# A change to a kernel

A Trainium2 kernel in raw Bass. Each change is traced through the code before it is run; then its result is given, and at the end why.

## The inputs

From the reference program:

~~~python
D_MODEL = 1024
BATCH = 1
SEQ = 128
DEPTH = 2
DEC_BATCH = 1
DEC_SEQ = 1024
PAST_LEN = 128
GRID_W = 64
N_EVEN = (DEPTH + 1) // 2
N_ODD = DEPTH // 2
ATT_WIDTH = D_MODEL // 2
POOL_WIDTH = D_MODEL - ATT_WIDTH
ATT_HEADS = 4
ATT_DH = ATT_WIDTH // (2 * ATT_HEADS)
ATT_DV = 2 * ATT_DH
Q_BLOCK = 128
ROPE_BASE = 10000.0
POOL_WINDOWS = (2, 4, 8, 16)
POOL_GROUP = POOL_WIDTH // len(POOL_WINDOWS)
GLA_HEADS = 4
GLA_DK_TOTAL = D_MODEL // 2
GLA_DV_TOTAL = D_MODEL
GLA_DK = GLA_DK_TOTAL // GLA_HEADS
GLA_DV = GLA_DV_TOTAL // GLA_HEADS
GATE_RANK = 16
GATE_TEMP = 16.0
CHUNK = 64
ODD_IN = 2 * GLA_DK_TOTAL + 2 * GLA_DV_TOTAL + 2 * GATE_RANK
FFN_HIDDEN = ((8 * D_MODEL + 3 * 256 - 1) // (3 * 256)) * 256
EPS = 1e-6
kernel_name = "hybrid_diffattn_pool_gla_prefix_dit_step"
F32 = jnp.float32
_drawn_inputs = setup_inputs
def setup_inputs(seed: int = 0) -> dict:
    key = jax.random.key(seed)
    ks = jax.random.split(key, 32)
    def nrm(k, shape, scale):
        return jax.random.normal(k, shape, F32) * scale
    D = D_MODEL
    return {
        "x_prompt": nrm(ks[0], (BATCH, SEQ, D), 1.0),
        "x_sample": nrm(ks[1], (DEC_BATCH, DEC_SEQ, D), 1.0),
        "c": nrm(ks[2], (DEC_BATCH, D), 1.0),
        "cache_attn_k": nrm(ks[3], (DEC_BATCH, N_EVEN, PAST_LEN, ATT_HEADS, 2, ATT_DH), 1.0),
        "cache_attn_v": nrm(ks[4], (DEC_BATCH, N_EVEN, PAST_LEN, ATT_HEADS, ATT_DV), 1.0),
        "state_gla": nrm(ks[5], (DEC_BATCH, N_ODD, 2, GLA_HEADS, GLA_DK, GLA_DV), 0.5),
        "c_ctx": nrm(ks[6], (D,), 1.0),
        "norm1_g": 1.0 + nrm(ks[7], (DEPTH, D), 0.05),
        "norm2_g": 1.0 + nrm(ks[8], (DEPTH, D), 0.05),
        "w_mod": nrm(ks[9], (DEPTH, D, 6 * D), 0.5 * D ** -0.5),
        "b_mod": nrm(ks[10], (DEPTH, 6 * D), 0.02),
        "w_in_even": nrm(ks[11], (N_EVEN, D, 3 * ATT_WIDTH + POOL_WIDTH), D ** -0.5),
        "lam_params": nrm(ks[12], (N_EVEN, 4, ATT_DH), 0.1),
        "subln_g": 1.0 + nrm(ks[13], (N_EVEN, ATT_WIDTH), 0.05),
        "w_pool": nrm(ks[14], (N_EVEN, len(POOL_WINDOWS), POOL_GROUP, POOL_GROUP), POOL_GROUP ** -0.5),
        "pool_scale": 1.0 + nrm(ks[15], (N_EVEN, POOL_WIDTH), 0.1),
        "w_out_even": nrm(ks[16], (N_EVEN, D, D), D ** -0.5),
        "w_in_odd": nrm(ks[17], (N_ODD, D, ODD_IN), D ** -0.5),
        "w_gate_up": nrm(ks[18], (N_ODD, 2, GATE_RANK, GLA_DK_TOTAL), GATE_RANK ** -0.5),
        "b_gate": nrm(ks[19], (N_ODD, 2, GLA_DK_TOTAL), 0.1),
        "gla_norm_g": 1.0 + nrm(ks[20], (N_ODD, GLA_DV_TOTAL), 0.05),
        "w_out_odd": nrm(ks[21], (N_ODD, GLA_DV_TOTAL, D), GLA_DV_TOTAL ** -0.5),
        "w_ffn_in": nrm(ks[22], (DEPTH, D, 2 * FFN_HIDDEN), D ** -0.5),
        "w_ffn_out": nrm(ks[23], (DEPTH, FFN_HIDDEN, D), FFN_HIDDEN ** -0.5),
        "final_g": 1.0 + nrm(ks[24], (D,), 0.05),
    }
def setup_inputs(seed=0):
    import zlib
    import numpy as np
    out = dict(_drawn_inputs(seed))
    spreads = {}
    factors = {'cache_attn_k': 5.096,
     'cache_attn_v': 4.338,
     'state_gla': 8.0,
     'lam_params': 3.79,
     'subln_g': 3.496,
     'pool_scale': 2.696,
     'gla_norm_g': 5.919,
     'norm2_g': 2.883}
    for name, (base, spread) in spreads.items():
        noise = np.random.default_rng([zlib.crc32(name.encode()), seed]).standard_normal(out[name].shape)
        drawn = base * np.exp(spread * noise) if base else spread * noise
        out[name] = jnp.asarray(drawn.astype(out[name].dtype))
    for name, factor in factors.items():
        out[name] = (out[name] * factor).astype(out[name].dtype)
    return out
~~~

## The kernel

This version passes the check below. Parts that the changes do not touch are left out, as marked.

~~~python
from contextlib import ExitStack
import concourse.bass as bass
from concourse import mybir
F32 = mybir.dt.float32
F32R = mybir.dt.float32r
U32 = mybir.dt.uint32
ALU = mybir.AluOpType
ACT = mybir.ActivationFunctionType
AX_X = mybir.AxisListType.X
P = 128
D = 1024
KT = D // P
# ... lines 13 to 15 left out
NC = 3
CW = T // NC
# ... lines 18 to 31 left out
PADW = PAD + CTX + 2 * PAD + LAT + PAD
# ... lines 33 to 43 left out
def build(nc, inp, out):
    base = (nc.sbuf_base + 63) // 64 * 64
    def at(name, shape, dtype, offset):
        return nc.alloc_sbuf_tensor_at(name, shape, dtype, offset=base + offset)
    XB = 4 * KT * T
    C0 = 6656
    HH0, HL0, X0, W0 = C0, C0 + XB, C0 + 2 * XB, C0 + 3 * XB
# ... lines 51 to 62 left out
    ones = const("ones", [P, P])
# ... lines 64 to 114 left out
    def scale_columns(dve, n):
        kind = (SCALE1, SCALE2)[n % 2]
        dve.scalar_tensor_tensor(out=amod[:, n], in0=mod[:, n // 2, kind * KT:(kind + 1) * KT, :], scalar=1.0,
                                 in1=gnorm[:, n].unsqueeze(2).broadcast_to([P, KT, 2]), op0=ALU.add, op1=ALU.mult)
    mod_flat = mod[:].rearrange("p l m v -> p (l m) v")
    bmod_flat = bmod[:].rearrange("p l m -> p (l m)")
    class ModulationBeside:
        def __init__(self, sem, k, ps, offset, small, m0, tiles, scales=(), junk=None):
            self.m0, self.tiles, self.scales = m0, tiles, scales
            self.wmt = [at(f"wmt{k}_{j}", [P, D], F32, offset + j * 4 * D) for j in range(2)]
            self.silu_row = at(f"silu_row{k}", [P, 2, D], F32, offset + 8 * D)
            self.acc = at(f"macc{k}", [P, 4, 2], F32, small)
            assert tiles % 4 == 0 and max(small + 32, offset + 16 * D) <= END
            self.row_in, self.row_silu = sem("row_in"), sem("row_silu")
            self.wmt_in, self.wmt_used = [sem(f"wmt_in{j}") for j in range(2)], sem("wmt_used")
            self.mod_taken = sem("mod_taken")
            if ps is None:
                self.unused = at(f"munused{k}", [P, D], F32, junk)[:]
            else:
                self.unused = ps[:, 6:8].rearrange("p b n -> p (b n)")
# ... lines 135 to 143 left out
        def multiply(self, dve, n):
# ... lines 145 to 154 left out
            if n % 4 == 3:
                group = slice(self.m0 + n - 3, self.m0 + n + 1)
                dve.wait_ge(self.wmt_used, 2 * n + 2)
                dve.tensor_tensor(mod_flat[:, group], self.acc[:], bmod_flat[:, group].unsqueeze(2).broadcast_to([P, 4, 2]),
                                  ALU.add).then_inc(self.mod_taken, 1)
        def finish(self, dve):
            if self.scales:
                dve.wait_ge(self.mod_taken, self.tiles // 4)
            for n in self.scales:
                scale_columns(dve, n)
    def product(pe, acc, w_hi, w_lo, in_hi, in_lo, first, last, resumed=False):
        pe.matmul(acc, w_hi, in_hi, start=first, stop=False, skip_group_check=resumed)
# ... lines 167 to 178 stand in the diff
            added = 0
            self.place, self.adds = {}, {}
            for e, (ft, c) in enumerate(order):
                if c in self.adds:
                    added += 1
                self.adds[c] = added
                self.place[ft, c] = (e, None if self.first(ft, c) else added - 1)
        def first(self, ft, c):
# ... lines 187 to 195 stand in the diff
            if a is None or (ft, c) in self.order[len(self.order) - self.direct:]:
                return
# ... lines 198 to 204 stand in the diff
            mm = pe.matmul(bank, ones[:], self.stat[:, c], start=True, stop=not direct)
# ... lines 206 to 212 stand in the diff
            self.power(act, c)
        def logarithm(self, act, c, bank):
            act.wait_ge(self.averaged, c + 1)
            act.activation(self.stat[:, c], bank, ACT.Ln, bias=eps[:], scale=1.0 / D).then_inc(self.logged, 1)
        def power(self, act, c):
            act.wait_ge(self.logged, c + 1)
            act.activation(self.stat[:, c], self.stat[:, c], ACT.Exp, scale=-0.5).then_inc(self.rooted, 1)
        def scale(self, dve, c, kk):
            if kk == 0:
                dve.wait_ge(self.rooted, c + 1)
            for cols, v in pieces[c]:
                loc = slice(cols.start - c * CW, cols.stop - c * CW)
                last = dve.scalar_tensor_tensor(out=hl_f32[:, kk, cols], in0=x[:, kk, cols], scalar=amod[:, self.n, kk, v:v + 1],
                                                in1=self.stat[:, c, loc], op0=ALU.mult, op1=ALU.mult)
            last.then_inc(self.scaled, 1)
        def high_part(self, act, c, kk):
            act.wait_ge(self.scaled, KT * c + kk + 1)
            for cols, v in pieces[c]:
                last = act.activation(hh[:, kk, cols], hl_f32[:, kk, cols], ACT.Identity,
                                      bias=mod[:, self.layer, self.shift * KT + kk, v:v + 1])
            last.then_inc(self.high, 1)
        def low_part(self, dve, c, kk):
            dve.wait_ge(self.high, KT * c + kk + 1)
            for cols, v in pieces[c]:
                last = dve.scalar_tensor_tensor(out=hl[:, kk, cols], in0=hl_f32[:, kk, cols],
                                                scalar=mod[:, self.layer, self.shift * KT + kk, v:v + 1],
                                                in1=hh[:, kk, cols].bitcast(F32), op0=ALU.add, op1=ALU.subtract)
            last.then_inc(self.low, 1)
        def scale_final(self, dve, c, kk):
            if kk == 0:
                dve.wait_ge(self.rooted, c + 1)
            dve.scalar_tensor_tensor(out=hl_f32[:, kk, cs[c]], in0=x[:, kk, cs[c]], scalar=gnorm[:, self.n, kk:kk + 1],
                                     in1=self.stat[:, c], op0=ALU.mult, op1=ALU.mult).then_inc(self.scaled, 1)
# ... lines 246 to 253 left out
    class FirstGlaHead:
        def __init__(self):
            TB = 4 * T
            self.q_t = at("first_q_t", [P, 2, T], F32, W0 + 16 * TB)
            self.qk = at("first_qk", [P, 2, T], F32, W0 + 18 * TB)
            self.k_t = at("first_k_t", [P, 2, T], F32, W0 + 2 * TB)
            self.decay = at("first_decay", [P, 2, NCHUNK], F32, W0 + 20 * TB + 16 * P)
# ... lines 261 to 265 left out
        def load(self, sp):
            for dst, j, done in ((self.q_t, 6, self.sums_in), (self.qk, 0, self.qk_in)):
                sp.dma_start(dst[:], gla_dram[j:j + 2].rearrange("m p t -> p m t")).then_inc(done, 16)
# ... lines 269 to 290 left out
    class OddProjection:
# ... lines 292 to 298 left out
        def __init__(self, sem, k, ps, w_dram, ffn):
            self.ps, self.w_dram, self.ffn, self.norm = ps, w_dram, ffn, None
            WB = 4 * D
            o = W0
            self.raw = [at(f"oraw{k}_{j}", [P, D], F32, o + j * WB) for j in range(2)]
            self.ex_raw = at(f"exraw{k}", [P, KT * DH], F32, o + 2 * WB)
            self.ex_hi = at(f"exhi{k}", [P, KT, DH], F32R, o + 2 * WB + 4 * KT * DH)
            self.ex_lo = at(f"exlo{k}", [P, KT, DH], F32R, o + 2 * WB + 8 * KT * DH)
            self.whi = at(f"owhi{k}", [P, self.NB, KT, P], F32R, W0 + 6 * WB)
            self.wlo = at(f"owlo{k}", [P, self.NB, KT, P], F32R, W0 + 10 * WB)
            o = W0 + 14 * WB
            self.turn = at(f"turn{k}", [P, 2, T], F32, o)
            self.turn_flat = self.turn[:].rearrange("p j t -> p (j t)")
            self.gd = at(f"gd{k}", [DH, T], F32, o + 8 * T)
            self.up = at(f"up{k}", [48, HEADS, P], F32, o + 12 * T)
            assert 12 * T + 4 * HEADS * P <= 4 * WB
            o = W0 + 18 * WB
            self.mods = ModulationBeside(lambda name: sem("odd_" + name), f"{k}_odd", None, o, o + 20 * D, 8 * KT, 24, (3,), junk=o + 16 * D)
            self.z = at(f"z{k}", [P, 2, T], F32, X0)
            self.soft = at(f"soft{k}", [P, 2, T], F32, X0 + 8 * T)
            self.decay_sum = at(f"decay_sum{k}", [P, 2, T], F32, X0 + 16 * T)
            self.scan_mask = at(f"scan_mask{k}", [P, T], F32, X0 + 24 * T)
            self.w_in = [sem(f"ow_in{j}") for j in range(2)]
            self.w_high, self.w_low, self.used_part = sem("ow_high"), sem("ow_low"), sem("used_part")
            self.copied, self.silu_out = sem("copied"), sem("silu_out")
            self.tile_out, self.sums_out = [sem(f"tile_out{j}") for j in range(2)], sem("sums_out")
            self.extra_in, self.extra_high_done, self.extra_low_done = sem("extra_in"), sem("extra_high"), sem("extra_low")
            self.extra_mm, self.extra_out = sem("extra_mm"), sem("extra_out")
            self.up_in, self.mask_in, self.spilled = sem("up_in"), sem("mask_in"), sem("spilled")
            self.z_done, self.z_out = sem("z_done"), sem("z_out")
            self.soft_step, self.gate_sum, self.scanned = sem("soft_step"), sem("gate_sum"), sem("scanned")
            self.head = first_gla_head
            self.head.begin(sem)
# ... lines 332 to 344 left out
        def sync(self, sp):
# ... lines 346 to 377 left out
            for c in range(NC):
                sp.wait_ge(self.ffn["added"], self.ffn["before_last"] + KT * (c + 1))
# ... lines 380 to 424 left out
        def scalar(self, act):
# ... lines 426 to 435 left out
            def softplus(h):
# ... lines 437 to 442 left out
                act.activation(self.soft[:], self.soft[:], ACT.Ln, bias=ones[:, 0:1]).then_inc(self.soft_step, 1)
# ... lines 444 to 480 left out
        def tensor(self, pe, mean_bank):
# ... lines 482 to 491 left out
            def first_pair():
                pe.wait_ge(self.extra_low_done, 1)
                pe.wait_ge(self.ffn["added"], self.ffn["before_last"] + NC * KT)
# ... lines 495 to 551 left out
        def vector(self, dve):
            def gate_sums(h):
# ... lines 554 to 560 left out
                dve.tensor_tensor_scan(self.decay_sum[:, 0], self.scan_mask[:], self.z[:, 0], 0.0, ALU.mult,
                                       ALU.add).then_inc(self.scanned, 1)
                dve.tensor_tensor_scan(self.decay_sum[:, 1, ::-1], self.scan_mask[:], self.z[:, 1, ::-1], 0.0, ALU.mult,
                                       ALU.add).then_inc(self.scanned, 1)
# ... lines 565 to 609 left out
    class OutWeights:
        place = (0, 1, 2, 1, 2, 0, 1, 2)
        tile_ahead = {3: 1, 4: 2, 5: 0, 6: 3, 7: 4}
        def __init__(self, name, w_dram, raw_off, first_off, over_raw_in=False):
            self.over_raw_in = over_raw_in
            def sem(what):
                semaphores.append(nc.alloc_semaphore(f"{name}_{what}"))
                return semaphores[-1]
            WB = 4 * D
            self.w_dram = w_dram
            self.raw = [at(f"{name}_raw{j}", [P, D], F32, raw_off + j * WB) for j in range(2)]
            off = [first_off, W0 + 18 * WB, W0 + 20 * WB]
            self.whi = [at(f"{name}_whi{j}", [P, KT, P], F32R, off[j]) for j in range(3)]
            self.wlo = [at(f"{name}_wlo{j}", [P, KT, P], F32R, off[j] + WB) for j in range(3)]
            self.w_in, self.w_high, self.w_low = [sem(f"w_in{j}") for j in range(2)], sem("w_high"), sem("w_low")
# ... lines 625 to 639 left out
    class LastHead:
# ... lines 641 to 644 left out
        def __init__(self, o_tok, esum, ss, rinv, oscale, half):
            self.o_tok, self.esum, self.ss, self.rinv, self.oscale, self.half = o_tok, esum, ss, rinv, oscale, half
            self.blocks = (range(0, 4), range(4, 8), range(8, 9))
# ... lines 648 to 651 left out
        def bank(self, b):
# ... lines 653 to 655 left out
        def scales(self, pool):
# ... lines 657 to 661 left out
            pool.tensor_scalar(self.oscale, self.oscale, 1.0 / P, EPS, ALU.mult, ALU.add).then_inc(self.scale_step, 1)
# ... lines 663 to 671 left out
        def turn(self, pe, b):
# ... lines 673 to 676 left out
            for j, t in enumerate(self.blocks[b]):
                mm = pe.transpose(self.bank(b)[:, j * P:(j + 1) * P], self.o_tok[:, t], ident[:])
            mm.then_inc(self.turned, 1)
        def high(self, act, b):
            act.wait_ge(self.turned, b + 1)
            act.activation(o_hi[HEADS - 1][:, self.cols(b)], self.bank(b), ACT.Copy,
                           scale=subg[:, HEADS - 1:HEADS]).then_inc(self.o_high, 1)
        def low(self, dve, b):
            dve.wait_ge(self.o_high, b + 1)
            dve.scalar_tensor_tensor(out=o_lo[HEADS - 1][:, self.cols(b)], in0=self.bank(b), scalar=subg[:, HEADS - 1:HEADS],
# ... lines 687 to 698 left out
    class LastGlaHead:
# ... lines 700 to 704 left out
        def __init__(self, o_tok, ss, rstd, half):
            self.o_tok, self.ss, self.rstd, self.half = o_tok, ss, rstd, half
            self.blocks = (range(0, 4), range(4, 8), range(8, 9))
# ... lines 708 to 714 left out
        def scales(self, pool):
            pool.tensor_scalar(self.rstd, self.ss, DK_SCALE * DK_SCALE / (2 * P), EPS, ALU.mult, ALU.add).then_inc(self.rooted, 1)
# ... lines 717 to 720 left out
        def turn(self, pe, b):
            j, blocks, cols, bank = self.part(b)
# ... lines 723 to 726 left out
            for i, t in enumerate(blocks):
                mm = pe.transpose(bank[:, i * P:(i + 1) * P], self.o_tok[:, t, j * P:(j + 1) * P], ident[:])
            mm.then_inc(self.turned, 1)
        def finish(self, dve, b):
            j, blocks, cols, bank = self.part(b)
            tile = self.first + j
            dve.wait_ge(self.turned, b + 1)
            dve.scalar_tensor_tensor(out=hl_f32[:, tile, cols], in0=bank, scalar=vnorm[:, tile:tile + 1],
                                     in1=hh_f32[:, tile, cols], op0=ALU.mult, op1=ALU.mult).then_inc(self.finished, 1)
        def high(self, act, b):
            j, blocks, cols, bank = self.part(b)
            act.wait_ge(self.finished, b + 1)
            act.activation(hh[:, self.first + j, cols], hl_f32[:, self.first + j, cols], ACT.Copy).then_inc(self.o_high, 1)
        def low(self, dve, b):
            j, blocks, cols, bank = self.part(b)
# ... lines 742 to 756 left out
    def trunk(layer, weights, residual, in_hi, in_lo, first_mod, MODS, scales=(), odd=None, result=None, pending=None):
        s, sem, ps, k = stage()
        N = FFN_PAIRS
        LAST = KT - 2
        with s:
            WB = 4 * D
            raw_in = at(f"raw_in{k}", [P, 2, 2 * D], F32, W0)
            wi_hi = at(f"wi_hi{k}", [P, 2, 2, KT, P], F32R, W0 + 6 * WB)
            wi_lo = at(f"wi_lo{k}", [P, 2, 2, KT, P], F32R, W0 + 10 * WB)
            wo_hi = at(f"wo_hi{k}", [P, 2, 2, KT // 2, P], F32R, W0 + 14 * WB)
            wo_lo = at(f"wo_lo{k}", [P, 2, 2, KT // 2, P], F32R, W0 + 16 * WB)
            wo_raw = at(f"wo_raw{k}", [P, 2, 2, KT // 2, P], F32, W0 + 16 * WB)
            s_hi = at(f"s_hi{k}", [P, 4, KT // 2, P], F32R, W0 + 2 * WB)
            s_lo = at(f"s_lo{k}", [P, 4, KT // 2, P], F32R, W0 + 4 * WB)
            s_raw = at(f"s_raw{k}", [P, 4, KT // 2, P], F32, W0 + 4 * WB)
            o = W0 + 18 * WB
            hid = at(f"hid{k}", [P, 2, NC, CW], F32, o)
            homes = ([o + 8 * T + 4 * CW * j for j in range(8)] + [W0 + 8 * WB + 4 * CW * j for j in range(5)]
                     + [W0 + 12 * WB + 4 * CW * j for j in range(5)])
# ... lines 776 to 780 left out
            order = [(m, c) for m in range(LAST) for c in range(NC)] + [(m, c) for c in range(NC) for m in (LAST, LAST + 1)]
            norm = Seam(sem, k, "mid", W0 + 4 * WB, order, 2 * layer + 1, layer, SHIFT2)
            mods = ModulationBeside(sem, k, None, W0 + 14 * WB, o + 4 * WB, first_mod, MODS, scales, junk=W0 + (10 if weights.over_raw_in else 2) * WB)
            MOD_AHEAD = pending.mods_ahead if pending is not None else 0
            place = {v: e for e, v in enumerate(order)}
# ... lines 786 to 789 left out
            if pending is not None:
                pending.begin(lambda name: sem("pending_" + name), ps)
            late = pending.late if pending is not None else ()
# ... lines 793 to 814 left out
            wsum, tsum = sem("wsum"), sem("tsum")
            made, silu_done, hid_done, fac_high, fac_low = sem("made"), sem("silu_done"), sem("hid_done"), sem("fac_high"), sem("fac_low")
            out_acc, added = sem("out_acc"), sem("added")
            f_in, f_out = inp["w_ffn_in"][layer], inp["w_ffn_out"][layer]
            L = N - 1
            BL = N_ITEMS * L
            closing = [(ft, c) for c in range(NC) for ft in range(KT)]
            end_bank = [ps[:, b, 0:CW] for b in (4, 0, 5)]
            x_final = lambda c, ft: BL + KT * c + ft + 1
            y_out = sem("y_out")
            if odd is not None:
                odd = OddProjection(sem, k, ps, odd, dict(win_low=win_low, made=made, out_acc=out_acc, added=added, before_last=BL))
# ... lines 827 to 833 stand in the diff
                def stream(g):
                    sp.dma_start(x[:, 2 * g:2 * g + 2], residual[:, 2 * g:2 * g + 2]).then_inc(x_in[g], 16)
                def load_in(i, t):
                    if weights.over_raw_in and isinstance(i, int):
                        if t == 0:
                            sp.wait_ge(weights.w_low, KT)
                        else:
                            sp.wait_ge(multiplied, NC * LAST)
                    sp.dma_start(raw_in[:, t], f_in[t]).then_inc(first_in[t], 16)
                def load_unit(i, t, ab):
                    wait(sp, win_low, i, 4, 2 * t + ab - 1)
# ... lines 845 to 855 left out
                if pending is None:
# ... lines 857 to 886 left out
                if odd is not None:
                    odd.sync(sp)
                    return
                for c in range(NC):
                    for g in range(KT // 2):
                        sp.wait_ge(tail.scaled, KT * c + 2 * g + 2)
# ... lines 893 to 895 left out
            def _(act):
# ... lines 897 to 923 left out
                def silu(i, n, t, c, bank):
                    wait(act, made, i, 12, bank[0] + 1)
                    if n == 0:
                        wait(act, fac_low, i, 9, 0)
                    act.activation(hid[:, t, c], ps[:, bank[0] % 4, 0:CW], ACT.Silu).then_inc(silu_done, 1)
# ... lines 929 to 947 left out
                def square_final(c, ft):
                    act.wait_ge(added, x_final(c, ft))
                    tail.square(act, ft, c)
# ... lines 951 to 969 left out
                if pending is None:
# ... lines 971 to 973 left out
                if pending is not None:
# ... lines 975 to 977 left out
                if pending is not None:
# ... lines 979 to 991 left out
                norm.root(act, 0, mean_bank[0])
# ... lines 993 to 998 left out
                norm.root(act, 1, mean_bank[1])
# ... lines 1000 to 1002 left out
                norm.root(act, 2, mean_bank[2])
# ... lines 1004 to 1028 left out
                if odd is not None:
                    odd.extra_high(act)
# ... lines 1031 to 1033 left out
                tail.root(act, 0, end_bank[0])
                silu(L, 5, 1, 2, (10,))
                if odd is not None:
                    for kk in range(4):
                        tail.high_part(act, 0, kk)
                    tail.high_part(act, 0, 4)
                    plain_high(5)
                    tail.high_part(act, 0, 5)
                    square_final(1, 0)
                    square_final(1, 1)
                    tail.high_part(act, 0, 6)
                    square_final(1, 2)
                    tail.high_part(act, 0, 7)
                    for ft in range(3, KT):
                        square_final(1, ft)
                    odd.cast(act, 0)
                    odd.cast(act, 1)
                    for ft in range(4):
                        square_final(2, ft)
                    tail.root(act, 1, end_bank[1])
                    for ft in range(4, KT):
                        square_final(2, ft)
                    for kk in range(KT):
                        tail.high_part(act, 1, kk)
                        if kk == 4:
                            tail.root(act, 2, end_bank[2])
                    for kk in range(KT):
                        tail.high_part(act, 2, kk)
                    odd.scalar(act)
                    return
# ... lines 1064 to 1075 stand in the diff
                def split_in(t):
                    pool.wait_ge(win_high, 2 * t + 2)
                    pool.tensor_tensor(wi_lo[:, t].rearrange("p a k n -> p (a k n)"), raw_in[:, t],
                                       wi_hi[:, t].rearrange("p a k n -> p (a k n)").bitcast(F32), ALU.subtract).then_inc(win_low, 2)
                def split_unit(i, t, ab):
                    wait(pool, win_high, i, 4, 2 * t + ab + 1)
                    pool.tensor_tensor(wi_lo[:, 0, ab].rearrange("p k n -> p (k n)"), raw_in[:, 0, ab * D:(ab + 1) * D],
                                       wi_hi[:, 0, ab].rearrange("p k n -> p (k n)").bitcast(F32), ALU.subtract).then_inc(win_low, 1)
                def split_out(i):
                    wait(pool, wout_high, i, 2, 1)
                    wait(pool, wsum, i, 4, 4)
                    pool.tensor_tensor(wo_lo[:].rearrange("p t h k n -> p (t h k n)"), wo_raw[:].rearrange("p t h k n -> p (t h k n)"),
# ... lines 1088 to 1101 left out
                if pending is not None:
# ... lines 1103 to 1129 left out
                if odd is not None:
                    odd.extra_low(pool)
                for c in range(2):
                    for ft in range(KT):
                        tail.total(pool, ft, c)
                if odd is not None:
                    odd.split(pool, 0)
                for ft in range(KT):
                    tail.total(pool, ft, 2)
                if odd is not None:
                    odd.split(pool, 1)
                if odd is not None:
                    odd.gpsimd(pool)
            @block.tensor
            def _(pe):
                def tile(m, c, kks=range(KT)):
# ... lines 1146 to 1148 left out
                    for kk in kks:
                        mm = product(pe, bank_at(m, c), weights.hi(m)[:, kk], weights.lo(m)[:, kk], in_hi(kk, cs[c]), in_lo(kk, cs[c]),
                                     kk == 0, kk == kks[-1] and kks is not early)
                    if kks is not early:
# ... lines 1153 to 1160 left out
                def item(i, e):
                    what, m, bank, ft, c = items[e]
                    acc = ps[:, bank, 0:CW]
# ... lines 1164 to 1166 left out
                    wait(pe, added, i, N_ITEMS, before_in_bank(e))
# ... lines 1168 to 1181 left out
                def hidden(i, n, beside=(), order=blocks):
                    t, ab, c = order[n]
# ... lines 1184 to 1191 left out
                    elif n == 11 and order is last_blocks:
# ... lines 1193 to 1205 left out
                def contract(c, fts=range(KT)):
                    pe.wait_ge(fac_low, 9 * L + (4, 5, 6)[c])
                    pe.wait_ge(wout_low, 2 * L + 1)
                    for ft in fts:
                        pe.wait_ge(added, BL + (max(0, KT * c + ft - 3)))
                        for t in range(2):
                            f = plain_fac[t, c]
                            mm = product(pe, ps[:, 4 + ft % 4, 0:CW], wo_hi[:, t, ft // 4, ft % 4], wo_lo[:, t, ft // 4, ft % 4],
                                         fac_hi[f][:], fac_lo[f][:], t == 0, t == 1)
                        mm.then_inc(out_acc, 1)
# ... lines 1216 to 1223 left out
                if pending is not None:
# ... lines 1225 to 1234 left out
                for m in range(2 if pending is not None else 0, LAST):
# ... lines 1236 to 1264 left out
                body(1)
                with pe.Fori(2, L) as i:
                    body(i)
                for n, beside in enumerate(portions(CLOSING)):
                    hidden(L, n, beside)
                for n in range(6, 9):
                    hidden(L, n, order=last_blocks)
                contract(0)
                hidden(L, 9, order=last_blocks)
                tail.mean(pe, 0, end_bank[0])
                for n in (10, 11):
# ... lines 1276 to 1288 stand in the diff
                def evict(m, c):
                    dve.wait_ge(multiplied, place[m, c] + 1)
                    dve.wait_ge(x_in[m // 2], 16)
                    for cols, v in pieces[c]:
                        loc = slice(cols.start - c * CW, cols.stop - c * CW)
                        last = dve.scalar_tensor_tensor(out=x[:, m, cols], in0=bank_at(m, c)[:, loc],
                                                        scalar=mod[:, layer, GATE1 * KT + m, v:v + 1], in1=x[:, m, cols],
                                                        op0=ALU.mult, op1=ALU.add)
                    last.then_inc(taken, 1)
                def gate(i, n, t, c, block):
                    wait(dve, silu_done, i, 6, n + 1)
                    wait(dve, made, i, 12, block + 1)
                    dve.tensor_tensor(hid[:, t, c], ps[:, block % 4, 0:CW], hid[:, t, c], ALU.mult).then_inc(hid_done, 1)
                def add_into(ft, c, bank):
                    for cols, v in pieces[c]:
                        loc = slice(cols.start - c * CW, cols.stop - c * CW)
                        last = dve.scalar_tensor_tensor(
                            out=x[:, ft, cols], in0=ps[:, bank, loc],
                            scalar=mod[:, layer, GATE2 * KT + ft, v:v + 1], in1=x[:, ft, cols],
                            op0=ALU.mult, op1=ALU.add)
                    last.then_inc(added, 1)
                def add(i, e):
                    what, m, bank, ft, c = items[e]
                    wait(dve, out_acc, i, N_ITEMS, e + 1)
                    if before_in_x(e) is not None:
                        wait(dve, added, i, N_ITEMS, before_in_x(e))
                    add_into(ft, c, bank)
                def plain_add(c, fts=range(KT)):
                    for ft in fts:
                        dve.wait_ge(out_acc, BL + KT * c + ft + 1)
                        add_into(ft, c, 4 + ft % 4)
                def weight_sums(i):
# ... lines 1321 to 1323 left out
                    dve.tensor_tensor(s[0], a21, a22, ALU.add).then_inc(wsum, 1)
# ... lines 1325 to 1350 left out
                def late_factors(i):
                    hidden_sum(i, 4, hid[:, 1, 2], hid[:, 0, 2], ALU.subtract)
                    hidden_sum(i, 2, fac_raw[4][:], hid[:, 0, 1], ALU.add)
# ... lines 1354 to 1356 left out
                def portions(i, counts):
                    a = 0
                    for n, count in enumerate(counts):
                        for e in range(a, a + count):
                            add(i - 1, e)
# ... lines 1362 to 1374 left out
                if pending is not None:
# ... lines 1376 to 1412 left out
                plain_add(0)
                gate(L, 4, 1, 1, 9)
                plain_low(4)
                if odd is not None:
                    tail.through(dve, 0, 0, 4)
                    gate(L, 5, 1, 2, 11)
                    tail.through(dve, 0, 4, 7)
                    plain_low(5)
                    tail.through(dve, 0, 7, 8)
                    plain_add(1, range(0, 3))
                    tail.through(dve, 0, 8, 9)
                    plain_add(1, range(3, 6))
                    tail.through(dve, 0, 9, KT + 2)
                    plain_add(1, range(6, KT))
                    plain_add(2)
                    odd.vector(dve)
                    return
                for kk in range(4):
                    tail.scale_final(dve, 0, kk)
                gate(L, 5, 1, 2, 11)
                plain_low(5)
                plain_add(1, range(0, 4))
# ... lines 1435 to 1443 stand in the diff
        KALL = T + CTX
        UN = NT
        UNITS = HEADS * UN
        KB = NT
        with s:
            set0 = P0_OFF
            o = w_off
            cv = at(f"cv{k}", [P, HEADS, P], F32, o)
            wp = at(f"wp{k}", [P, HEADS, P], F32, o + 2048)
            o += 4096
            turned_q = at(f"turned_q{k}", [P, LAT], F32, o)
# ... lines 1455 to 1525 left out
            def _(sp):
                def turn_heads(src, dst, done):
                    for b in range(8):
                        to, of = slice(16 * b, 16 * b + 16), slice(16 * (b ^ 1), 16 * (b ^ 1) + 16)
                        sp.dma_start(dst[to, :], src[of, lat]).then_inc(done, 16)
# ... lines 1531 to 1533 left out
                for dst, src in ((cos, inp["c_cos"]), (sin, inp["c_sin"])):
                    sp.dma_start(dst[:], src).then_inc(trig_in, 16)
# ... lines 1536 to 1547 left out
            def _(dve):
# ... lines 1549 to 1559 left out
                def rope_sum(h, n):
                    src, t = (q_of, k_of)[n](h), (turned_q, turned_k)[n]
                    dve.wait_ge(rope_part, 4 * (h - 1) + 2 * n + 2)
                    dve.tensor_tensor(src[:, lat], src[:, lat], t[:], ALU.add).then_inc(roped, 1)
                def combine(n):
# ... lines 1565 to 1572 left out
                    dve.scalar_tensor_tensor(out=prob[0][r][:, 0:w], in0=prob[1][r][:, 0:w], scalar=w1[:, r:r + 1],
                                             in1=prob[0][r][:, 0:w], op0=ALU.mult, op1=ALU.add).then_inc(combined, 1)
# ... lines 1575 to 1611 left out
            def _(act):
# ... lines 1613 to 1642 left out
                def exps(n):
# ... lines 1644 to 1646 left out
                    for a in range(2):
                        act.wait_ge(maxed, 2 * n + a + 1)
                        dst, src = prob[a][r], ps[:, 3 * a:3 * a + 3, 0:CW]
                        if u == 0:
                            act.activation(dst[:, 0:CTX], ps[:, 3 * a, 0:CTX], ACT.Exp, bias=nmax[:, r, a:a + 1],
                                           accum_out=esum[:, h % 2, a, u:u + 1]).then_inc(exped, 1)
                        else:
                            act.activation(dst[:].rearrange("p (b n) -> p b n", b=NC), src, ACT.Exp, bias=nmax[:, r, a:a + 1],
# ... lines 1655 to 1710 left out
            def _(pool):
# ... lines 1712 to 1720 left out
                def scales(h):
# ... lines 1722 to 1728 left out
                    pool.tensor_scalar(oscale[:, r], oscale[:, r], 1.0 / P, EPS, ALU.mult, ALU.add).then_inc(final_step, 1)
# ... lines 1730 to 1846 left out
    def opening(w_dram, result, w_off):
        s, sem, ps, k = stage()
# ... lines 1849 to 1851 left out
        with s:
# ... lines 1853 to 1863 left out
            stat = at(f"stat{k}", [P, T], F32, o)
            even = at(f"even{k}", [P, T], F32, o + 4 * T)
            odd = [stat, at(f"odd{k}", [P, T], F32, o + 8 * T)]
# ... lines 1867 to 1880 left out
            squared, summed, averaged, logged, rooted = (sem("squared"), sem("summed"), sem("averaged"), sem("logged"),
# ... lines 1882 to 1900 left out
            def _(sp):
# ... lines 1902 to 1925 left out
                for p in range(PAIRS):
# ... lines 1927 to 1933 left out
                    if p == 2:
                        sp.wait_ge(rows_done, GROUPS)
                        for dst, src in ((cos, inp["c_cos"]), (sin, inp["c_sin"])):
                            sp.dma_start(dst[:], src).then_inc(trig_in, 16)
# ... lines 1938 to 1946 left out
            def _(act):
# ... lines 1948 to 1965 left out
                for g in range(GROUPS):
                    act.wait_ge(x_in[g], 16)
                    if g:
                        act.wait_ge(summed, g)
                    act.activation(even[:], x[:, 2 * g], ACT.Square).then_inc(squared, 1)
                act.wait_ge(cleared, 3)
                act.activation(silu_c[:, 0, 0:1], ones[:, 0:1], ACT.Ln)
                act.wait_ge(averaged, GROUPS)
                act.activation(stat[:].rearrange("p (b n) -> p b n", b=NC), ps[:, 0:NC, 0:CW], ACT.Ln, bias=eps[:],
                               scale=1.0 / D).then_inc(logged, 1)
                act.wait_ge(logged, 1)
                act.activation(stat[:], stat[:], ACT.Exp, scale=-0.5).then_inc(rooted, 1)
# ... lines 1978 to 1993 left out
            def _(pool):
                pool.memset(silu_pad[:], 0.0).then_inc(cleared, 1)
                pool.memset(ones[:], 1.0).then_inc(cleared, 1)
# ... lines 1997 to 2014 left out
                def double(g, b):
                    src, dst, n = win[0 if b == 0 else 1 + (b - 1) % 2], win[1 + b % 2], PADW + 1 - (2 << b)
                    then(pool.tensor_tensor(dst[:, 0:n], src[:, 0:n], src[:, 1 << b:n + (1 << b)], ALU.add))
# ... lines 2018 to 2041 left out
            def _(pe):
# ... lines 2043 to 2074 left out
                for g in range(GROUPS):
                    pe.wait_ge(summed, g + 1)
                    for c in range(NC):
                        mm = pe.matmul(ps[:, c, 0:CW], ones[:], odd[g % 2][:, cs[c]], start=g == 0, stop=g == GROUPS - 1)
# ... lines 2079 to 2102 left out
            def _(dve):
                def total(g):
# ... lines 2105 to 2107 left out
                    dve.tensor_tensor(odd[g % 2][:], x[:, 2 * g + 1], x[:, 2 * g + 1], ALU.mult).then_inc(own_squared, 1)
                    dve.wait_ge(squared, g + 1)
                    dve.wait_ge(own_squared, g + 1)
                    dve.tensor_tensor(odd[g % 2][:], odd[g % 2][:], even[:], ALU.add).then_inc(summed, 1)
                def modulation_of(g):
                    dve.wait_ge(mod_done, g + 1)
                    tiles = slice(2 * g, 2 * g + 2)
                    dve.tensor_tensor(kinds(mod[:, 0, 0:2 * KT])[:, :, tiles],
                                      ps[:, 7, 8 * g:8 * g + 8].rearrange("p (a m v) -> p a m v", a=2, v=2),
                                      bmod[:, 0, 0:2 * KT].rearrange("p (a m) -> p a m", a=2)[:, :, tiles].unsqueeze(3).broadcast_to([P, 2, 2, 2]),
                                      ALU.add).then_inc(modulated, 1)
                    dve.wait_ge(modulated, 2 * g + 1)
                    dve.scalar_tensor_tensor(out=amod[:, 0, tiles], in0=mod[:, 0, SCALE1 * KT + 2 * g:SCALE1 * KT + 2 * g + 2], scalar=1.0,
                                             in1=gnorm[:, 0, tiles].unsqueeze(2).broadcast_to([P, 2, 2]), op0=ALU.add,
# ... lines 2122 to 2135 left out
                def scale(kk):
                    for cols, v in ((slice(0, CTX), 0), (slice(CTX, T), 1)):
                        last = dve.scalar_tensor_tensor(out=hl_f32[:, kk, cols], in0=x[:, kk, cols], scalar=amod[:, 0, kk, v:v + 1],
                                                        in1=stat[:, cols], op0=ALU.mult, op1=ALU.mult)
                    last.then_inc(scaled, 1)
                def low_part(kk):
                    dve.wait_ge(high, kk + 1)
                    for cols, v in ((slice(0, CTX), 0), (slice(CTX, T), 1)):
                        last = dve.scalar_tensor_tensor(out=hl[:, kk, cols], in0=hl_f32[:, kk, cols],
                                                        scalar=mod[:, 0, SHIFT1 * KT + kk, v:v + 1], in1=hh[:, kk, cols].bitcast(F32),
                                                        op0=ALU.add, op1=ALU.subtract)
                    last.then_inc(low, 1)
                def rope(n):
# ... lines 2149 to 2161 left out
                    dve.tensor_tensor(src[:, lat], src[:, lat], turned[:], ALU.add).then_inc(roped, 1)
# ... lines 2163 to 2165 left out
                dve.tensor_reduce(sgn[:], rot_t[:], AX_X, ALU.add, negate=True)
                dve.tensor_reduce(pick[:], ident[:].rearrange("p (q n) -> p n q", n=32)[:, 0:2], AX_X, ALU.add).then_inc(picked, 1)
# ... lines 2168 to 2189 left out
                dve.tensor_reduce(lamw[:, 0:2], lamp[:, 0:3:2], AX_X, ALU.add).then_inc(lam_step, 1)
                dve.tensor_scalar(subg[:], subg[:], 1.0 - LAM_INIT, None, ALU.mult)
                for p in range(PAIRS):
# ... lines 2193 to 2196 left out
                    if p == 0:
# ... lines 2198 to 2200 left out
                        dve.tensor_scalar(neglam[:], lamw[:, 4:5], -LAM_INIT, None, ALU.add)
                mods.finish(dve)
    def gla(weights, first_head):
        s, sem, ps, k = stage()
        TB = 4 * T
        OC = 2 * P
        NPAIR = NCHUNK // 2
        KVS = 2 * NPAIR
        with s:
# ... lines 2210 to 2246 left out
            for n in range(KVS):
# ... lines 2248 to 2255 left out
                for src, m, dst in todo:
                    group.append((d, src, m, dst, latest[d]))
                    count += 1
                    latest[d] = count
                    made.setdefault((d, dst), count)
# ... lines 2261 to 2338 left out
            def _(act):
# ... lines 2340 to 2364 left out
                def out_of_psum(h, t):
                    n = NT * h + o_place[t]
                    src, dst = ps[:, 6 + n % 2, 0:OC], o_tok[h % 2][:, t]
# ... lines 2368 to 2371 left out
                    act.activation(dst, src, ACT.Square, accum_out=ss[h % 2][:, t:t + 1]).then_inc(squared, 1)
                    act.wait_ge(squared, n + 1)
                    act.activation(dst, src, ACT.Copy).then_inc(o_out, 1)
# ... lines 2375 to 2402 left out
            def _(pool):
# ... lines 2404 to 2413 left out
                def root(h):
                    n = 4 * h
                    pool.wait_ge(squared, NT * (h + 1))
                    need(pool, normed, NT * h)
                    pool.tensor_scalar(rstd[:], ss[h % 2][:], DK_SCALE * DK_SCALE / OC, EPS, ALU.mult, ALU.add).then_inc(rooted, 1)
                    pool.wait_ge(rooted, n + 1)
                    pool.tensor_tensor(rstd[:], rstd[:], half[:], ALU.pow).then_inc(rooted, 1)
                    pool.wait_ge(rooted, n + 2)
                    pool.tensor_scalar(rstd[:], rstd[:], DK_SCALE, None, ALU.mult).then_inc(rooted, 2)
# ... lines 2423 to 2429 left out
                for h in range(HEADS):
                    if h + 1 < HEADS:
                        keys(h + 1, 0)
                    if h >= 1:
                        root(h - 1)
# ... lines 2435 to 2443 left out
            def _(dve):
# ... lines 2445 to 2448 left out
                def scores_out(h, r):
# ... lines 2450 to 2452 left out
                    dst = a_t[h % 2][:, blocks.start:blocks.stop]
                    dve.wait_ge(a_done, ROUNDS * h + r + 1)
                    if d == 0:
                        if r == 0:
                            need(dve, o_done, NT * (h - 1))
                        dve.tensor_tensor(dst, src, twice.broadcast_to([P, w, P]), ALU.mult).then_inc(a_out, 1)
                    else:
                        dve.wait_ge(a_out, ROUNDS * h + r - len(BLOCKS) + 1)
                        dve.copy_predicated(dst, strict.bitcast(U32).broadcast_to([P, w, P]), src).then_inc(a_out, 1)
                def step(h, n):
                    dve.wait_ge(kv_done, KVS * h + n + 1)
                    for d, src, chunk, dst, before in updates[n]:
                        kv = ps[:, KV_BANKS[n % 2][chunk % 2], 0:OC]
                        if dst == d:
                            need(dve, states_out, 32 * h)
                        elif h >= 1:
                            dve.wait_ge(o_done, NT * (h - 1) + o_place[dst // 2] + 1)
                        if src is None:
                            dve.tensor_scalar(state[d][:, dst], kv, 1.0, None, ALU.mult).then_inc(stepped, 1)
                        else:
# ... lines 2473 to 2476 left out
                            dve.scalar_tensor_tensor(out=state[d][:, dst], in0=state[d][:, src],
                                                     scalar=decay[h % 2][:, d, chunk:chunk + 1], in1=kv,
                                                     op0=ALU.mult, op1=ALU.add).then_inc(stepped, 1)
# ... lines 2480 to 2490 left out
                dve.tensor_tensor(mask_gla[:, 0], mask_gla[:, 0], a_t[1][:, 0], ALU.add).then_inc(masked, 1)
# ... lines 2492 to 2508 left out
            def _(pe):
# ... lines 2510 to 2540 left out
                def outputs(h, t):
# ... lines 2542 to 2549 left out
                    bank = 6 + n % 2
                    pe.matmul(ps[:, bank, 0:OC], a_t[h % 2][:, t], v_tok[h % 2][:, t], start=True, stop=False, skip_group_check=True)
                    for d, c in inter[t]:
                        rows = slice(c % 2 * GCH, (c % 2 + 1) * GCH)
                        mm = pe.matmul(ps[rows, bank, 0:OC], q_t[h % 2][:, d, c * GCH:(c + 1) * GCH], state[d][:, c],
# ... lines 2555 to 2588 left out
    even_out = OutWeights("even_out", inp["w_out_even"], W0 + 40 * D, W0 + 48 * D)
    first_gla_head = FirstGlaHead()
    last_head = attention(qkvu, WQ, even_out)
    trunk(0, even_out, inp["x"], lambda kk, cols: (o_hi[kk] if kk < HEADS else p_hi[kk - HEADS])[:, cols],
          lambda kk, cols: (o_lo[kk] if kk < HEADS else p_lo[kk - HEADS])[:, cols], MOD_FIRST + 36, 12, (2,), odd=inp["w_in_odd"], pending=last_head)
    recycle()
    odd_out = OutWeights("odd_out", inp["w_out_odd"], W0, W0 + 8 * D, over_raw_in=True)
# ... lines 2596 to 2599 left out
def layout(a):
# ... lines 2601 to 2605 left out
        kk, n = w.shape
# ... lines 2607 to 2624 left out
    order = []
    for h in range(HEADS):
        order += [h, 4 + h, 8 + 2 * h, 9 + 2 * h, 16 + 2 * h, 17 + 2 * h]
    r["w_in_odd"] = tiles(w[:, :ODD_TILES * P])[order]
# ... lines 2629 to 2662 left out
    e = np.ones((P, len(WINDOWS), 2, PAD), np.float32)
# ... lines 2664 to 2668 left out
    scan = np.ones((P, T), np.float32)
# ... lines 2670 to 2691 left out
~~~

## The check

Each version is built for the chip and then run in the instruction-level simulator with its race detector on. The run must end, and the outputs must be finite and agree with the reference within bounds. A version can fail by a data race, a semaphore race, a deadlock, NaN or inf, wrong values, a read of memory that it has not written, or a refusal by the build. The simulator fills memory that was never written with NaN and refuses most reads of bytes that still belong to an earlier tile. The race detector takes semaphore waits and drains, with what follows from them, as order. Queue order serves between TensorE's matmuls and transposes, except in the row-tile case below; on another engine it does not order a compute instruction's write after an earlier compute instruction's read, whatever the distance. It also counts as data races, when nothing orders them, two engines on one PSUM bank and 32-partition quadrant, reads included; two matmuls from different row tiles of one tiling mode into one bank and quadrant; and two Pool instructions in which different Q7 cores both read or both write the same 16 partitions, the cores being counted from each operand's start partition. A wait on an engine's compute instruction covers its earlier compute instructions. Most reads of SBUF or PSUM bytes last written under another tensor's name are refused, padding included.

## Change 1, to the kernel above

~~~diff
--- before.py
+++ after.py
@@ -167,12 +167,12 @@
         pe.matmul(acc, w_hi, in_lo, start=False, stop=False, skip_group_check=resumed)
         return pe.matmul(acc, w_lo, in_hi, start=False, stop=last, skip_group_check=resumed)
     class Seam:
-        def __init__(self, sem, k, tag, offset, order, n, layer=None, shift=None, direct=0):
-            self.order, self.n, self.layer, self.shift, self.direct = order, n, layer, shift, direct
+        def __init__(self, sem, k, tag, offset, order, n, layer=None, shift=None, direct=0, ring=2, more=0):
+            self.order, self.n, self.layer, self.shift, self.direct, self.ring = order, n, layer, shift, direct, ring
             k = f"{k}_{tag}"
             sem = lambda name, sem=sem: sem(f"{tag}_{name}")
             self.stat = at(f"stat{k}", [P, NC, CW], F32, offset)
-            self.sq = [at(f"sq{k}_{j}", [P, CW], F32, offset + 4 * CW * (NC + j)) for j in range(2)]
+            self.sq = [at(f"sq{k}_{j}", [P, CW], F32, offset + 4 * CW * (NC + j) if j < 2 else more + 4 * CW * (j - 2)) for j in range(ring)]
             self.squared, self.summed, self.averaged = sem("squared"), sem("summed"), sem("averaged")
             self.logged, self.rooted = sem("logged"), sem("rooted")
             self.scaled, self.high, self.low = sem("scaled"), sem("high"), sem("low")
@@ -187,9 +187,9 @@
             return next(f for f, b in self.order if b == c) == ft
         def square(self, act, ft, c):
             e, a = self.place[ft, c]
-            if a is not None and a >= 2:
-                act.wait_ge(self.summed, a - 1)
-            dst = self.stat[:, c] if a is None else self.sq[a % 2][:]
+            if a is not None and a >= self.ring:
+                act.wait_ge(self.summed, a - self.ring + 1)
+            dst = self.stat[:, c] if a is None else self.sq[a % self.ring][:]
             act.activation(dst, x[:, ft, cs[c]], ACT.Square).then_inc(self.squared, 1)
         def total(self, pool, ft, c):
             e, a = self.place[ft, c]
@@ -198,7 +198,7 @@
             pool.wait_ge(self.squared, e + 1)
             if a:
                 pool.wait_ge(self.summed, a)
-            pool.tensor_tensor(self.stat[:, c], self.stat[:, c], self.sq[a % 2][:], ALU.add).then_inc(self.summed, 1)
+            pool.tensor_tensor(self.stat[:, c], self.stat[:, c], self.sq[a % self.ring][:], ALU.add).then_inc(self.summed, 1)
         def mean(self, pe, c, bank):
             direct = [v for v in self.order[len(self.order) - self.direct:] if v[1] == c]
             pe.wait_ge(self.summed, self.adds[c] - len(direct))
@@ -206,7 +206,7 @@
             for v in direct:
                 e, a = self.place[v]
                 pe.wait_ge(self.squared, e + 1)
-                mm = pe.matmul(bank, ones[:], self.sq[a % 2][:], start=False, stop=v == direct[-1])
+                mm = pe.matmul(bank, ones[:], self.sq[a % self.ring][:], start=False, stop=v == direct[-1])
             mm.then_inc(self.averaged, 1)
         def root(self, act, c, bank):
             self.logarithm(act, c, bank)
@@ -827,7 +827,7 @@
                 tail = Seam(sem, k, "end", W0 + 4 * WB, closing, 2, 1, SHIFT1)
                 odd.norm = tail
             else:
-                tail = Seam(sem, k, "end", W0 + 4 * WB, closing, 4, direct=2)
+                tail = Seam(sem, k, "end", W0 + 4 * WB, closing, 4, direct=4, ring=4, more=W0 + 2 * WB)
             block = s.enter_context(nc.Block())
             @block.sync
             def _(sp):
@@ -1064,12 +1064,11 @@
                 plain_high(5)
                 for ft in range(KT):
                     square_final(1, ft)
-                for ft in range(6):
+                for ft in range(3):
                     square_final(2, ft)
-                tail.logarithm(act, 1, end_bank[1])
-                for ft in range(6, KT):
+                tail.root(act, 1, end_bank[1])
+                for ft in range(3, KT):
                     square_final(2, ft)
-                tail.power(act, 1)
                 tail.root(act, 2, end_bank[2])
             @block.gpsimd
             def _(pool):
@@ -1276,13 +1275,15 @@
                     hidden(L, n, order=last_blocks)
                 pe.wait_ge(tail.logged, 1)
                 contract(1)
-                contract(2, range(0, 6))
+                first_fts = 6 if odd is not None else 3
+                contract(2, range(0, first_fts))
                 pe.wait_ge(silu_done, 6 * N)
                 tail.mean(pe, 1, end_bank[1])
-                contract(2, range(6, KT))
+                contract(2, range(first_fts, KT))
                 if odd is not None:
                     odd.tensor(pe, end_bank[2])
                 else:
+                    pe.wait_ge(added, x_final(2, 5))
                     tail.mean(pe, 2, end_bank[2])
             @block.vector
             def _(dve):
@@ -1435,9 +1436,11 @@
                 for kk in range(4, KT):
                     tail.scale_final(dve, 0, kk)
                     plain_add(1, range(kk, kk + 1))
-                plain_add(2)
+                plain_add(2, range(0, 7))
+                tail.scale_final(dve, 1, 0)
+                plain_add(2, range(7, KT))
                 for c in (1, 2):
-                    for kk in range(KT):
+                    for kk in range(1 if c == 1 else 0, KT):
                         tail.scale_final(dve, c, kk)
     def attention(qkvu, w_off, weights):
         s, sem, ps, k = stage()
~~~

### Trace

1. Hunks in order.
   - Seam `__init__`: new `ring`, `more`. Slots `sq[0..1]` stay after `stat`; slots from 2 up sit at `more`.
   - `square`, `total`, `mean`: modulus 2 becomes `ring`, and the reuse wait becomes `summed >= a-ring+1`.
   - Second trunk's `tail`: `direct=4, ring=4, more=W0 + 2 * WB`.
   - ACT: squares of chunk 2 split 3/5 around a whole `tail.root(act, 1, ...)`.
   - PE: `contract(2)` split 3/5 when `odd is None`, and a new wait on `added` before the last mean (bank 5).
   - DVE: `scale_final(1, 0)` moves between `plain_add(2, range(0, 7))` and the last add.

2. Numbering over `closing` (c outer, ft inner, KT = 8). The first ft of each chunk has a = None. Chunk 0 has a = 0..6, chunk 1 has 7..13, chunk 2 has 14..20, so `adds` = 7, 14, 21. With direct=4 the last four entries are (4,2)..(7,2), a = 17..20, slots 1, 2, 3, 0. These are four distinct slots, so all four squares can be live together. `total` returns for them, leaving `summed` at a maximum of 17.

3. Are any waits beyond 17? `square` waits a-3: a=4 waits 1, a=10 waits 7, a=17 waits 14, a=20 waits 17. `mean(2)` waits 21-4 = 17. All are reachable. For reuse, a=17 writes slot 1, last read by total a=13, which makes `summed` 14. And a=20 writes slot 0, last read by a=16, which makes 17. The Pool read is complete in each case. Means 0 and 1 have an empty `direct` list and wait for 7 and 14, with `stop=not direct` true. Other Seams keep ring 2, and `more=0` is not evaluated into an address for j < 2.

4. Bytes of the new slots: CW = 384 (closing T = 1152), 1536 bytes each, at W0+8192..9728 and W0+9728..11264. `s_hi` occupies W0+8192..16384, and `raw_in[:, 1]` covers the same range. Can a live `s_hi` be overwritten? The first writes are a=2 at (3,0) and a=3 at (4,0), with no `summed` wait now. But `square_final` waits `added, x_final(c, ft)`: BL+4 and BL+5. Those adds wait `out_acc`, incremented by `contract(0)`, which PE issues after `hidden(L, n, beside)` carries the previous iteration's items. The Trainium skill's TensorE page says matmuls start and complete in program order, so item reads of `s_hi` have finished. This closes on the printed order.

5. Other tenants there: `split_unit` reads only `raw_in[:, 0, ab * D...]`, W0 to W0+8192, below the slots. The modulation junk for the second trunk is at W0+10*WB, since `odd_out` has `over_raw_in=True`. `odd_out`'s first weight buffer, at W0+8*D, belongs to the projection before the FFN. The cast that writes `s_hi` is left out, as is whether anything of it runs for iteration L. `stat` already takes the sibling `s_lo`/`s_raw` space, and the item list printed for L comes from L-1. Nothing printed keeps `s_hi` alive. Each slot is wholly written by `square` under its own name before Pool or PE reads it.

6. Bank 5: `contract(2)` uses bank 4+ft%4, so ft 1 and 5 use bank 5, and `mean(2)` writes bank 5. Earlier `summed` 19 implied square (5,2) and thus its add. Now `summed` 17 implies only (3,2). Can the `start=True` matmul meet DVE still reading (5,2)? `pe.wait_ge(added, x_final(2, 5))` waits BL+16+5+1 = BL+22, exactly the add of (5,2). After it DVE reads only banks 6 and 7. Closed by that added line.

7. Bank 0 with `mean(1)` three contracts earlier. Its last tenant is block 8 (8%4=0), a silu source; `pe.wait_ge(silu_done, 6 * N)` still stands before the mean. The last gates read blocks 9 and 11, banks 1 and 3. ACT's logarithm reads bank 0 after `averaged` 2, while PE goes on in banks 4..7. No collision.

8. Deadlock, run by hand:
   - PE issues `contract(1)`, then `contract(2, 0..2)` with waits `added` BL+13..15. DVE supplies BL+16 from `plain_add(1)`, interleaved with chunk 0 scaling, whose `rooted` 1 comes from ACT's earlier root.
   - `mean(1)` waits `summed` 14: squares of chunk 1 on ACT need `added` up to BL+16, and Pool adds them. Reached.
   - ACT squares (0..2, 2) need BL+17..19, which DVE gives from the three contracts issued before the mean. Their reuse waits are `summed` 11 and 12. Then `root(1)` waits `averaged` 2. Reached.
   - PE `contract(2, 3..7)` waits BL+16..20; DVE adds 0..6 of chunk 2 go through, to BL+23, without ACT.
   - DVE `scale_final(1, 0)` waits `rooted` 2, from `root(1)`, which precedes square (3,2). Neither that root nor its mean needs BL+24.
   - DVE adds (7,2), giving BL+24; ACT squares (3..7, 2), a=20 waiting `summed` 17, for which Pool needs only square (3,2).
   - PE mean(2) sees `added` 22, `summed` 17 and `squared` 21..24, then root(2). The chain ends.

   A split with the ACT root after square (3,2) would need to be checked differently, but here both sides split at 3.

9. `scaled` order: eight from chunk 0, then (1,0), then (1,1..7), because the loop starts at 1 for c=1, then chunk 2. SP waits KT*c+2g+2 count in that same order. For kk ≥ 1 of chunk 1 the `rooted` wait is already passed at kk=0 on the same queue; chunk 2 waits 3 at its kk=0.

10. Data of the moved scale: x[:, 0, cs[1]] is ordered by `rooted` 2, through the chunk 1 squares and their `added` waits. It writes `hl_f32[:, 0, cs[1]]`; `rooted` 2 follows `mean(1)`, issued after `hidden(L, 11)`, so the FFN's reads of `hl` have ended. The following `plain_add(2, 7)` touches x[:, 7, cs[2]] and bank 7, disjoint. The operands are the same kinds as before.

11. In-place steps of root: Ln writes `stat[:, 1]` after `averaged` 2 (PE read done), and Exp waits `logged` 2. The same holds for chunk 2, whose four direct matmuls precede `averaged` 3. Accumulation in bank 5 begins with start=True and stops at (7,2). The sum has one `stat` holding ft 0..3 plus four squares: eight terms, correct. In the first trunk `first_fts` is 6, so it is unchanged.

12. Weighing: no fault was found. The riskiest new accesses are `mean(2)` into bank 5, closed by `pe.wait_ge(added, x_final(2, 5))`, and the slots over `s_hi`, closed by the `added` wait in `square_final`. What remains is the left-out code around `s_hi` in the last iteration. The forecast is a pass.

Verdict before the run: it passes the check (chance of passing: 91 in 100).

### Result

The version passed the check.

## Why change 1 passed

A near version read memory that it had not written, or went out of bounds:

~~~text
RuntimeError: Attempt to read data for sbuf tensor wi_hi5_14549 (id: 221) accessed memory that's potentially conflicting with
  - sq5_end_2_14596 (line 47, 
~~~

From that version to this one:

~~~diff
--- before.py
+++ after.py
@@ -168,10 +168,10 @@
         return pe.matmul(acc, w_lo, in_hi, start=False, stop=last, skip_group_check=resumed)
     class Seam:
-        def __init__(self, sem, k, tag, offset, order, n, layer=None, shift=None, direct=0, ring=2):
+        def __init__(self, sem, k, tag, offset, order, n, layer=None, shift=None, direct=0, ring=2, more=0):
             self.order, self.n, self.layer, self.shift, self.direct, self.ring = order, n, layer, shift, direct, ring
             k = f"{k}_{tag}"
             sem = lambda name, sem=sem: sem(f"{tag}_{name}")
             self.stat = at(f"stat{k}", [P, NC, CW], F32, offset)
-            self.sq = [at(f"sq{k}_{j}", [P, CW], F32, offset + 4 * CW * (NC + j)) for j in range(ring)]
+            self.sq = [at(f"sq{k}_{j}", [P, CW], F32, offset + 4 * CW * (NC + j) if j < 2 else more + 4 * CW * (j - 2)) for j in range(ring)]
             self.squared, self.summed, self.averaged = sem("squared"), sem("summed"), sem("averaged")
             self.logged, self.rooted = sem("logged"), sem("rooted")
@@ -828,5 +828,5 @@
                 odd.norm = tail
             else:
-                tail = Seam(sem, k, "end", W0 + 4 * WB, closing, 4, direct=4, ring=4)
+                tail = Seam(sem, k, "end", W0 + 4 * WB, closing, 4, direct=4, ring=4, more=W0 + 2 * WB)
             block = s.enter_context(nc.Block())
             @block.sync
@@ -1284,4 +1284,5 @@
                     odd.tensor(pe, end_bank[2])
                 else:
+                    pe.wait_ge(added, x_final(2, 5))
                     tail.mean(pe, 2, end_bank[2])
             @block.vector
~~~

The easiest break is where the two extra square slots lie. With `CW` = 384 a slot takes 1536 bytes. `stat` starts at `W0 + 4 * WB`, that is W0+16384, so slots 0 and 1 end at W0+24064.

In the near version the run simply went on. Slot 2 took W0+24064..25600 and slot 3 W0+25600..27136, but `wi_hi` begins at `W0 + 6 * WB`, W0+24576. Slot 2 thus overlaps its first 1024 bytes and slot 3 the next 1536. The message names exactly this pair: a read of `wi_hi5` against `sq5_end_2`. The check's rule decides it: most reads of bytes last written under another tensor's name are refused, this one among them. The reader is likely a late matmul of `hidden`; the message names no instruction.

`if j < 2 else more + 4 * CW * (j - 2)` with `more=W0 + 2 * WB` puts the slots at W0+8192..11264, inside `s_hi` and `raw_in[:, 1]`. The first new write, square (3,0), waits `added` >= BL+4. That add waits for `contract(0)`, issued after the `hidden` calls that carry the previous iteration's items. The Trainium skill states that matmuls start and complete in program order, so those items' reads of `s_hi` are over.

On a chip. No chip run of this version is shown, and a pass in the simulator leaves that open.

The trace in hindsight. The forecast was right. Step 4 decided it: it placed the new slots at W0+8192..11264, named `s_hi` and `raw_in[:, 1]` as the earlier owners, and closed the overwrite through `added` and `contract(0)`. Step 5 then cleared the other tenants. The slots 1, 2, 3, 0, the waits 14 and 17, and the bytes recount as written.

Step 5 left the cast that writes `s_hi` open and argued that nothing printed keeps it alive; the pass settles that for the simulator. Step 7 took block 8 as a silu source without the printed call. The trace never tested what a ring run on past slot 1 would hit, namely `wi_hi`.

To carry over. When a ring of buffers at fixed addresses grows, add up where each new slot ends against the next tensor's start, and follow the last reader of whatever lies there to a wait before the slot's first write.
